# A change to a kernel

A Trainium2 kernel in Tile for eight cores. Each change is traced through the code before it is run; then its result is given, and at the end why.

## The inputs

From the reference program:

~~~python
D_MODEL = 2048
BATCH = 1
SEQ = 1024
DEPTH = 1
ATTN_HEAD_DIM = 64
ATTN_WIDTH = D_MODEL // 2
ATTN_HEADS = ATTN_WIDTH // ATTN_HEAD_DIM
ATTN_KV_HEADS = ATTN_HEADS // 4
ATTN_GROUP = ATTN_HEADS // ATTN_KV_HEADS
ATTN_KV_COLS = ATTN_KV_HEADS * ATTN_HEAD_DIM
WINDOW = 128
BLOCK = 128
HALO = -(-WINDOW // BLOCK)
N_BUCKETS = 32
MAX_DISTANCE = 128
RET_WIDTH = D_MODEL - ATTN_WIDTH
RET_HEADS = 8
RET_VAL_DIM = RET_WIDTH // RET_HEADS
RET_KEY_DIM = RET_VAL_DIM // 2
RET_QK_COLS = RET_HEADS * RET_KEY_DIM
CHUNK = 128
ROPE_BASE = 10000.0
MIX_WIDTH = ATTN_WIDTH + RET_WIDTH
SPLIT_SIZES = (ATTN_WIDTH, ATTN_KV_COLS, ATTN_KV_COLS, ATTN_WIDTH,
               RET_QK_COLS, RET_QK_COLS, RET_WIDTH, RET_WIDTH)
IN_WIDTH = sum(SPLIT_SIZES)
EPS = 1e-6
kernel_name = 'hymba_swa_retention_block'
_drawn_inputs = setup_float32
def setup_float32(seed: int = 0) -> dict:
    key = jax.random.key(0)
    ks = jax.random.split(key, 12)
    f32 = jnp.float32
    x = jax.random.normal(ks[0], (BATCH, SEQ, D_MODEL), f32)
    norm_w = 1.0 + 0.02 * jax.random.normal(ks[1], (DEPTH, D_MODEL), f32)
    w_in = jax.random.normal(ks[2], (DEPTH, D_MODEL, IN_WIDTH), f32) * D_MODEL ** -0.5
    attn_sink = 0.5 * jax.random.normal(ks[3], (DEPTH, ATTN_HEADS), f32)
    rel_bias = 0.1 * jax.random.normal(ks[4], (N_BUCKETS, ATTN_HEADS), f32)
    attn_out_norm_w = 1.0 + 0.02 * jax.random.normal(ks[5], (DEPTH, ATTN_WIDTH), f32)
    scales = jnp.log(2.0 ** (5.0 + jnp.arange(RET_HEADS, dtype=f32)) - 1.0)
    ret_decay_fwd = scales[None] + 0.05 * jax.random.normal(ks[6], (DEPTH, RET_HEADS), f32)
    ret_decay_bwd = scales[None] + 0.05 * jax.random.normal(ks[7], (DEPTH, RET_HEADS), f32)
    ret_gn_w = 1.0 + 0.02 * jax.random.normal(ks[8], (DEPTH, RET_WIDTH), f32)
    w_out = jax.random.normal(ks[9], (DEPTH, MIX_WIDTH, D_MODEL), f32) * MIX_WIDTH ** -0.5
    final_norm_w = 1.0 + 0.02 * jax.random.normal(ks[10], (D_MODEL,), f32)
    return {'x': x, 'norm_w': norm_w, 'w_in': w_in, 'attn_sink': attn_sink,
            'rel_bias': rel_bias, 'attn_out_norm_w': attn_out_norm_w,
            'ret_decay_fwd': ret_decay_fwd, 'ret_decay_bwd': ret_decay_bwd,
            'ret_gn_w': ret_gn_w, 'w_out': w_out, 'final_norm_w': final_norm_w}
def setup_float32(seed=0):
    import zlib
    import numpy as np
    out = dict(_drawn_inputs(seed))
    spreads = {}
    factors = {'attn_sink': 8.0, 'attn_out_norm_w': 7.398, 'ret_gn_w': 8.0, 'final_norm_w': 2.863}
    for name, (base, spread) in spreads.items():
        noise = np.random.default_rng([zlib.crc32(name.encode()), seed]).standard_normal(out[name].shape)
        drawn = base * np.exp(spread * noise) if base else spread * noise
        out[name] = __import__('jax').numpy.asarray(drawn.astype(out[name].dtype))
    for name, factor in factors.items():
        out[name] = (out[name] * factor).astype(out[name].dtype)
    return out
def setup_inputs():
    return {k: jnp.asarray(v).astype(jnp.bfloat16) for k, v in setup_float32(0).items()}
~~~

## The kernel

This version passes the check below. Parts that the changes do not touch are left out, as marked.

~~~python
import math
import ml_dtypes
import numpy as np
from concourse import bass, mybir
from concourse.kernels.custom_comms.operand import DstId, remote_transfer
from concourse.libnrt import (
    PhysicalAddress,
    get_dma_mask_from_physical,
    logical_to_physical_core_id as l2p,
)
F32 = mybir.dt.float32
BF = mybir.dt.bfloat16
ALU = mybir.AluOpType
ACTF = mybir.ActivationFunctionType
POOL = mybir.EngineType.Pool
GROUPS = [list(range(8))]
EPS = 1e-6
NEG = -1e30
ORDER = [1, 2, 0, 3]
def input_shard_spec():
    g = ("core_b", "hbm")
    return {
# ... lines 23 to 68 left out
def _rope_table():
    inv = (np.float32(10000.0) ** (-np.arange(0, 64, 2, dtype=np.float32) / np.float32(64))).astype(np.float32)
    ang = (np.arange(1024, dtype=np.float32)[:, None] * inv[None, :]).astype(np.float32)
    t = np.zeros((2, 4, 128, 2, 64), np.float32)
    cos = np.cos(ang).reshape(2, 4, 128, 32)
    sin = np.sin(ang).reshape(2, 4, 128, 32)
    t[:, :, :, 0, 0::2] = cos
    t[:, :, :, 0, 1::2] = cos
    t[:, :, :, 1, 0::2] = sin
    t[:, :, :, 1, 1::2] = -sin
    return t.transpose(0, 2, 1, 3, 4).reshape(256, 512).copy()
def _core_table():
    t = np.zeros((8, 128, 2), np.float32)
    t[:4, :, 0] = NEG
    t[4:, :, 1] = NEG
    return t.reshape(1024, 2)
def kernel(tc, ins, outs):
# ... lines 86 to 90 left out
    t_core = nc.inline_tensor(_core_table(), name="tab_core")
    pid_s = nc.sync.partition_id()
    pid_a = nc.scalar.partition_id()
    g_s, g_a = pid_s % 4, pid_a % 4
    is0 = pid_s == 0
    with (
        tc.sbuf_pool(name="const", bufs=1) as K,
        tc.sbuf_pool(name="work", bufs=2) as W,
        tc.psum_pool(name="ps", bufs=1) as PS,
        tc.tile_pool(name="dr", bufs=1, space=bass.MemoryType.DRAM) as DR,
    ):
        xo = K.tile([128, 4, 512], BF, name="xo")
        xs = ins["x"][:]
        cbf = K.tile([128, 768], BF, name="cbf")
        cf = K.tile([128, 276], F32, name="cf")
        rope = K.tile([128, 4, 2, 64], F32, name="rope")
        lrm = K.tile([128, 2], F32, name="lrm")
        nwb = K.tile([128, 4], BF, name="nwb")
        w0f = K.tile([128, 16, 257], F32, name="w0")
        w0 = w0f[:].bitcast(BF)
        w1 = K.tile([128, 16, 384], BF, name="w1")
        w2 = K.tile([128, 16, 512], BF, name="w2")
        wo = K.tile([128, 16, 512], BF, name="wo")
        par = K.tile([128, 512], BF, name="par")
        fnw = K.tile([128, 512], BF, name="fnw")
        snk = K.tile([128, 4], BF, name="snk")
        dec = K.tile([128, 4], BF, name="dec")
        rb = K.tile([33, 4], BF, name="rb")
        w_in = ins["w_in"][:][0]
        win_w = w_in.rearrange("(j i p) c -> i p j c", j=4, i=4, p=128)
        win_k = w_in.rearrange("(k p) c -> p k c", p=128)
        w0v = w0[:, :, 0:512].rearrange("p (j i) c -> i p j c", i=4)
        def cols(base, width, gg):
            return bass.ds(gg * width + base, width)
        def bcast(ap, n, parts):
            return bass.AP(tensor=ap.tensor, offset=ap.offset, ap=[[0, parts], [1, n]])
        def w0load(i, e=None):
            ee, gg = (nc.sync, g_s) if e is None else (e, g_a)
            nc.sync.dma_start(out=w0v[i][:, :, 256:512], in_=win_w[i][:, :, cols(3584, 256, g_s)])
            ee.dma_start(out=w0v[i][:, :, 128:192], in_=win_w[i][:, :, cols(1024, 64, gg)])
            nc.sync.dma_start(out=w0v[i][:, :, 0:128], in_=win_w[i][:, :, cols(3072, 128, g_s)])
            ee.dma_start(out=w0v[i][:, :, 192:256], in_=win_w[i][:, :, cols(1280, 64, gg)])
        dv = dec[:].rearrange("p (h d) -> d p h", d=2)
        xv = xs[0].rearrange("(c p) k -> p c k", p=128)
        nc.sync.dma_start(out=xo[:, :, 0:256], in_=xv[:, :, 0:256])
        nc.scalar.dma_start(out=cbf[:, 0:256], in_=t_bf[:][:, 0:256])
        nc.sync.dma_start(out=nwb[:], in_=ins["norm_w"][:][0, :].rearrange("(i p) -> p i", p=128))
        nc.sync.dma_start(out=xo[:, :, 256:512], in_=xv[:, :, 256:512])
        w0load(0, nc.scalar)
        w0load(1)
        nc.sync.dma_start(out=rb[0:32, :], in_=ins["rel_bias"][:])
        nc.sync.dma_start(out=cbf[0:33, 256:768], in_=t_bf[:][0:33, 256:768])
        nc.sync.dma_start(out=dv[0], in_=bcast(ins["ret_decay_fwd"][:], 2, 128))
        nc.sync.dma_start(out=dv[1], in_=bcast(ins["ret_decay_bwd"][:], 2, 128))
        w0load(2)
        w0load(3)
        nc.sync.dma_start(out=rope[:].rearrange("p a b c -> p (a b c)"),
                          in_=t_rope[:][bass.ds((pid_s // 4) * 128, 128), :])
        ident = cbf[:, 0:128]
        flip = cbf[:, 128:256]
        xT = [K.tile([128, 4, 512], BF, name=f"xT{i}") for i in range(4)]
        stin = K.tile([128, 4, 4], F32, name="stin")
        kT = K.tile([128, 2, 768], BF, name="kT")
        vh = K.tile([128, 2, 64], BF, name="vh")
        E = K.tile([128, 2, 128], F32, name="E")
        AGR = [K.tile([128, 4, 128], F32, name=f"AGR{c}") for c in range(4)]
        AGA = [K.tile([128, 4, 129], F32, name=f"AGA{c}") for c in range(4)]
        xTf = K.tile([128, 4, 257], F32, name="xTf")
        xTo = xTf[:].bitcast(BF)
        nc.gpsimd.memset(xTf[:, :, 256:257], 0.0)
        FT = [xTf[:]] + [K.tile([128, 4, 257], F32, name=f"FT{c}")[:] for c in range(1, 4)]
        FT += [w0f[:, 4 * c:4 * c + 4, :] for c in range(4)]
        nc.gpsimd.memset(w0f[:, :, 256:257], 0.0)
        nc.gpsimd.memset(kT[:, 0, 0:128], 0.0)
        nc.gpsimd.memset(kT[:, 0, 640:768], 0.0)
        nc.gpsimd.memset(vh[:], 0.0)
        nc.gpsimd.memset(E[:], 0.0)
        QZ = [K.tile([128, 3, 2, 128], BF, name=f"QZ{n}") for n in range(2)]
        def arms(fn):
            for arm in tc.SwitchCoreId([POOL]):
                base = arm.logical - arm.logical % 8
                fn(arm, base, arm.logical % 8)
        def dst_of(arm, base, r):
            return PhysicalAddress.from_phys(l2p(base + r, arm.node_id_4))
        def group_send(cc, sends, local=None):
            def f(arm, base, me):
                half, g = me // 4, me % 4
                for sem, dst, src in sends:
                    ts = []
                    for j in range(4):
                        pa = dst_of(arm, base, half * 4 + j)
                        ts.append(remote_transfer(
                            dst_ids=[DstId(rid=pa.rid, pnc=pa.pnc)], dma_engine_mask=0xF << (4 * j),
                            remote_sem=sem.sem, src=src, dst=dst(g)))
                    cc.remote_dma_fused(ts, local_sem=local)
                if local is not None:
                    cc.wait_inc(local, 16 * len(sends), acquire_for_writing=[src for _, _, src in sends],
                                block_collective=True)
            arms(f)
        with tc.manual_schedule(engines={mybir.EngineType.PE, mybir.EngineType.DVE, mybir.EngineType.Activation, mybir.EngineType.SP, POOL}):
            nc.vector.memset(rb[32:33, :], 1.0)
            L = K.tile([128, 4, 2, 128], F32, name="L")
# ... lines 193 to 195 left out
            nw = K.tile([128, 4], F32, name="nw")
            nc.vector.tensor_copy(nw[:], nwb[:])
            ss = K.tile([128, 4], F32, name="ss")
            junk = K.tile([128, 512], BF, name="junk")
            junk2 = K.tile([128, 512], BF, name="junk2")
            def xtr(i, lo, hi, tag):
                pt = PS.tile([128, hi - lo, 128], BF, name=f"xt{i}{lo}", tag=tag, bufs=2)
                for c in range(lo, hi):
                    nc.tensor.transpose(pt[:, c - lo, :], xo[:, c, i * 128:(i + 1) * 128], ident)
                return pt
            def xev(pt, i, lo, hi, eng="v"):
                o, a = xTo[:, i, lo * 128:hi * 128], pt[:].rearrange("p c t -> p (c t)")
                if eng == "v":
                    nc.vector.tensor_scalar(out=o, in0=a, scalar1=nw[:, i:i + 1], scalar2=None, op0=ALU.mult)
                else:
                    nc.scalar.activation(out=o, in_=a, func=ACTF.Copy, scale=nw[:, i:i + 1])
            def xss(c):
                nc.vector.tensor_tensor_reduce(out=junk[:], in0=xo[:, c, :], in1=xo[:, c, :], scale=1.0, scalar=0.0,
                                               op0=ALU.mult, op1=ALU.add, accum_out=ss[:, c:c + 1])
            zz = K.tile([128, 1], F32, name="zz")
            nc.vector.memset(zz[:], 0.0)
# ... lines 217 to 223 left out
            for c in (2, 3):
                nc.scalar.activation(out=junk2[:], in_=xo[:, c, :], func=ACTF.Square, accum_out=ss[:, c:c + 1])
            xss(0)
            xss(1)
            xev(x1, 1, 0, 4)
            x3 = xtr(3, 0, 4, "s")
            xev(x2, 2, 0, 4)
            xev(x3, 3, 0, 4)
            nc.vector.memset(FT[3], 0.0)
            nc.scalar.dma_start(out=cf[:], in_=t_f32[:])
            nc.scalar.dma_start(out=snk[:], in_=bcast(ins["attn_sink"][:], 4, 128))
            nc.scalar.dma_start(out=lrm[:], in_=t_core[:][bass.ds(pid_a * 128, 128), :])
            with tc.collective(replica_groups=GROUPS, sems=9,
                               shared_outs=[t[:] for t in xT] + [stin[:], kT[:], vh[:], E[:]]) as cc:
                sends = [(cc.sems[0], lambda g: xT[0][:, g, 0:256], xTo[:, 0, 0:256]),
                         (cc.sems[8], lambda g: xT[0][:, g, 256:512], xTo[:, 0, 256:512])]
                sends += [(cc.sems[i], lambda g, i=i: xT[i][:, g, :], xTo[:, i, 0:512]) for i in range(1, 4)]
                sends.append((cc.sems[4], lambda g: stin[:, g, :], ss[:]))
                group_send(cc, sends, local=cc.sems[7])
                cc.wait_inc(cc.sems[0], 16, acquire=[xT[0][:, :, 0:256]])
                cc.wait_inc(cc.sems[8], 16, acquire=[xT[0][:, :, 256:512]])
                for i in range(1, 4):
                    cc.wait_inc(cc.sems[i], 16, acquire=[xT[i][:]])
                cc.wait_inc(cc.sems[4], 16, acquire=[stin[:]])
                p0 = [PS.tile([128, 512], F32, name=f"p0_{c}", tag=("mm", "o", "r", "mm")[c], bufs=(2, 1, 1, 2)[c]) for c in range(4)]
                def g0(i, order):
                    for c in order:
                        for j in range(4):
                            nc.tensor.matmul(p0[c][:], lhsT=xT[i][:, j, c * 128:(c + 1) * 128], rhs=w0[:, 4 * j + i, 0:512],
                                             start=(i == 0 and j == 0), stop=(i == 3 and j == 3))
                warm = PS.tile([128, 512], F32, name="warm", tag="s", bufs=2)
                for c in range(7):
                    nc.tensor.matmul(warm[:], lhsT=ident, rhs=xo[:, c % 4, :], start=True, stop=True)
                g0(0, range(4))
                g0(1, range(4))
                for k in (0, 8):
                    nc.sync.dma_start(out=w1[:, k:k + 8, 0:256], in_=win_k[:, k:k + 8, cols(0, 256, g_s)])
                    nc.sync.dma_start(out=w1[:, k:k + 8, 256:384], in_=win_k[:, k:k + 8, cols(2560, 128, g_s)])
                pe = PS.tile([4, 512], F32, name="pe", tag="s", bufs=2)
                nc.tensor.matmul(pe[:], lhsT=rb[:], rhs=cbf[0:33, 256:768], start=True, stop=True)
                ext = K.tile([4, 512], BF, name="ext")
                dext = DR.tile([4, 512], BF, name="dext")
                brev = K.tile([128, 4, 384], BF, name="brev")
                dap = dext[:]
                ab = K.tile([128, 4], F32, name="ab")
                rl = K.tile([128, 4], F32, name="rl")
                lg = K.tile([128, 6], F32, name="lg")
# ... lines 271 to 275 left out
                rst = K.tile([128, 4], F32, name="rst")
                rst8 = K.tile([128, 4], F32, name="rst8")
                rsth = K.tile([128, 4], F32, name="rsth")
                mh = cf[:, 269:270]
                nc.vector.tensor_reduce(out=rst[:], in_=stin[:].rearrange("p s c -> p c s"),
                                        axis=mybir.AxisListType.X, op=ALU.add)
                nc.vector.tensor_scalar(out=rst[:], in0=rst[:], scalar1=1.0 / 2048, scalar2=EPS, op0=ALU.mult, op1=ALU.add)
                nc.gpsimd.tensor_tensor(out=rst[:], in0=rst[:], in1=mh.to_broadcast([128, 4]), op=ALU.pow)
                nc.vector.tensor_scalar(out=rst8[:], in0=rst[:], scalar1=0.125, scalar2=None, op0=ALU.mult)
                nc.vector.tensor_scalar(out=rsth[:], in0=rst[:], scalar1=0.5, scalar2=None, op0=ALU.mult)
                nc.vector.tensor_copy(ext[:], pe[:])
                nc.sync.dma_start(out=dext[:], in_=ext[:])
                nc.sync.dma_start(out=brev[:], in_=bass.AP(tensor=dap.tensor, offset=dap.offset,
                                                             ap=[[1, 128], [512, 4], [1, 384]]))
                nc.sync.dma_start(out=w2[:, 0:8, 0:256], in_=win_k[:, 0:8, cols(1536, 256, g_s)])
                nc.sync.dma_start(out=w2[:, 0:8, 256:512], in_=win_k[:, 0:8, cols(4608, 256, g_s)])
                nc.sync.dma_start(out=w2[:, 8:16, 0:256], in_=win_k[:, 8:16, cols(1536, 256, g_s)])
                nc.sync.dma_start(out=w2[:, 8:16, 256:512], in_=win_k[:, 8:16, cols(4608, 256, g_s)])
                nc.sync.dma_start(out=par[:, 0:256], in_=bcast(ins["attn_out_norm_w"][:], 256, 128))
                nc.sync.dma_start(out=par[:, 256:512], in_=bcast(ins["ret_gn_w"][:], 256, 128))
                nc.sync.dma_start(out=fnw[:], in_=bcast(ins["final_norm_w"][:], 512, 128))
                nc.vector.tensor_tensor(out=lg[:, 0:4], in0=ab[:], in1=rl[:], op=ALU.add)
                nc.vector.tensor_scalar(out=lg[:, 0:4], in0=lg[:, 0:4], scalar1=-1.0, scalar2=None, op0=ALU.mult)
                lgv = lg[:, 0:4].rearrange("p (h d) -> d p h", d=2)
                nc.vector.tensor_scalar(out=lg[:, 4:6], in0=lgv[0], scalar1=cf[:, 270:271], scalar2=None, op0=ALU.mult)
                nc.vector.scalar_tensor_tensor(out=lg[:, 4:6], in0=lgv[1], scalar=cf[:, 271:272], in1=lg[:, 4:6],
                                               op0=ALU.mult, op1=ALU.add)
                dk = K.tile([128, 8], F32, name="dk")
# ... lines 304 to 306 left out
                ce = K.tile([128, 2, 5], F32, name="ce")
# ... lines 308 to 310 left out
                nc.scalar.activation(out=ce[:], in_=ce[:], func=ACTF.Exp)
                g0(2, range(4))
                g0(3, (0, 3))
                g0(3, (1, 2))
                vav = K.tile([128, 4, 320], BF, name="vav")
                T = K.tile([128, 2, 128], F32, name="T")
                def rope_op(ps, sc, c, nm, n=2):
                    t1 = W.tile([128, 2, 64], F32, name="t1" + nm)
                    t2 = W.tile([128, 2, 64], F32, name="t2" + nm)
                    r = W.tile([128, 2, 64], BF, name="r" + nm, bufs=n)
                    v = ps.rearrange("p (h e) -> p h e", h=2)
                    for t, s in ((t1, 0), (t2, 1)):
                        nc.vector.scalar_tensor_tensor(
# ... lines 324 to 329 left out
                def decay_op(r, d, nm, n=2):
                    o = W.tile([128, 2, 2, 64], BF, name=nm, bufs=n)
                    for h in range(2):
                        nc.gpsimd.tensor_tensor(
                            out=o[:, h], in0=r[:, h, :].unsqueeze(1).to_broadcast([128, 2, 64]),
                            in1=d[:, 2 * h:2 * h + 2].unsqueeze(2).to_broadcast([128, 2, 64]), op=ALU.mult)
                    return o
                kds = {}
                def kpost(c):
                    ps = p0[c]
                    s1 = rst[:, c:c + 1]
                    kr = rope_op(ps[:, 0:128], rst8[:, c:c + 1], c, "k", 4)
                    nc.scalar.activation(out=vav[:, c, :], in_=ps[:, 192:512], func=ACTF.Copy, scale=s1)
                    kk = W.tile([128, 2, 64], BF, name="kk", bufs=4)
                    nc.scalar.activation(out=kk[:], in_=ps[:, 128:192].unsqueeze(1).to_broadcast([128, 2, 64]),
                                         func=ACTF.Copy, scale=s1)
                    kds[c] = kk, kr, decay_op(kr, dk[:, 0:4], "kd", 4)
                def kt(c):
                    kk, kr, kd = kds[c]
                    tr = PS.tile([128, 2, 128], BF, name="ktr", tag="tr", bufs=2)
                    nc.tensor.transpose(tr[:, 0, :], kk[:].rearrange("p a b -> p (a b)"), ident)
                    nc.tensor.transpose(tr[:, 1, :], kr[:].rearrange("p a b -> p (a b)"), ident)
                    nc.scalar.copy(kT[:, :, (c + 1) * 128:(c + 2) * 128], tr[:])
                kvt = {}
                def kv(n):
                    kvt[n] = t = PS.tile([128, 2, 2, 128], F32, name="kv", tag="ro"[n], bufs=1)
                    for i, sl in enumerate(((0, 3), (1, 2))[n]):
                        for d in range(2):
                            c = (sl, 3 - sl)[d]
                            for h in range(2):
                                nc.tensor.matmul(t[64 * d:64 * d + 64, i, h, :], lhsT=kds[c][2][:, h, d, :],
                                                 rhs=vav[:, c, 64 + 128 * h:192 + 128 * h], start=True, stop=True)
                def kvs(sl):
                    return kvt[sl in (1, 2)][:, sl > 1]
                def st_(sl):
                    if sl == 0:
                        nc.scalar.copy(L[:, 1], kvs(0))
                        return
                    for h in range(2):
                        dst = L[:, sl + 1, h, :] if sl < 3 else T[:, h, :]
                        nc.vector.scalar_tensor_tensor(out=dst, in0=L[:, sl, h, :], scalar=ce[:, h, 4:5],
                                                       in1=kvs(sl)[:, h, :], op0=ALU.mult, op1=ALU.add)
                sp = K.tile([128, 2, 128], F32, name="sp")
                G = {c: {} for c in range(8)}
                St = K.tile([128, 4, 2, 128], BF, name="St")
                def g1mm(c, part):
                    if part == 0:
                        G[c]["p1"] = PS.tile([128, 384], F32, name="p1", tag="mm", bufs=2)
                    for k in range(8 * part, 8 * part + 8):
                        nc.tensor.matmul(G[c]["p1"][:], lhsT=xT[k % 4][:, k // 4, c * 128:(c + 1) * 128], rhs=w1[:, k, :],
                                         start=k == 0, stop=k == 15)
                def g1post(c):
                    if True:
                        ps = G[c]["p1"]
                        qr = rope_op(ps[:, 256:384], rst[:, c:c + 1], c, "q")
                        qd = decay_op(qr, dk[:, 4:8], "qd")
                        qa = W.tile([128, 256], BF, name="qa")
                        nc.scalar.activation(out=qa[:], in_=ps[:, 0:256], func=ACTF.Copy, scale=rst8[:, c:c + 1])
                        G[c]["q"] = qa, qr, qd
                def qt(c):
                    qa, qr, qd = G[c]["q"]
                    tr = PS.tile([128, 5, 128], BF, name="qtr", tag="tr", bufs=2)
                    for n, a in enumerate([qa[:, 0:128], qa[:, 128:256], qr[:].rearrange("p a b -> p (a b)"),
                                           qd[:, 0].rearrange("p a b -> p (a b)"), qd[:, 1].rearrange("p a b -> p (a b)")]):
                        nc.tensor.transpose(tr[:, n, :], a, ident)
                    G[c]["qtr"] = tr
                def qtpost(c):
                    tr = G[c]["qtr"]
                    qz = G[c]["qz"] = QZ[ORDER.index(c) % 2]
                    G[c]["qd"] = qdT = W.tile([128, 2, 128], BF, name="qdT")
                    for e in range(2):
                        nc.scalar.activation(out=qz[:, :, e, :], in_=tr[:, 0:3, :], func=ACTF.Copy, scale=cf[:, 270 + e:271 + e])
                    nc.scalar.copy(qdT[:], tr[:, 3:5, :])
                def g2mm(c, part):
                    if part == 0:
                        G[c]["p2"] = PS.tile([128, 512], F32, name="p2", tag="mm", bufs=2)
                    ps = G[c]["p2"]
                    for k in range(8 * part, 8 * part + 8):
                        nc.tensor.matmul(ps[:], lhsT=xT[k % 4][:, k // 4, c * 128:(c + 1) * 128], rhs=w2[:, k, :],
                                         start=k == 0, stop=k == 15)
                def g2post(c):
                    if True:
                        ps = G[c]["p2"]
                        th = W.tile([128, 512], F32, name="th")
                        gs = W.tile([128, 512], F32, name="gs")
                        sc = rsth[:, c:c + 1]
                        nc.vector.scalar_tensor_tensor(out=gs[:], in0=ps[:], scalar=sc, in1=par[:], op0=ALU.mult, op1=ALU.mult)
                        nc.scalar.activation(out=th[:], in_=ps[:], func=ACTF.Tanh, scale=sc)
                        G[c]["gt"] = gs
                        G[c]["th"] = th
                def gt_(c):
                    gs, th = G[c]["gt"], G[c]["th"]
                    nc.vector.scalar_tensor_tensor(out=gs[:], in0=th[:], scalar=1.0, in1=gs[:], op0=ALU.add, op1=ALU.mult)
                def sc_(c, hp):
                    g = G[c]
                    if hp == 0:
                        for n in ("mx", "nm", "sm"):
                            g[n] = W.tile([128, 4], F32, name=n)
                    S = [PS.tile([128, 384], F32, name="S", tag="s", bufs=2) for _ in range(2)]
                    for e in range(2):
                        nc.tensor.matmul(S[e][:], lhsT=g["qz"][:, hp, e, :], rhs=kT[:, 0, c * 128:c * 128 + 384], start=True, stop=True)
                    g["S", hp] = S
                def scpost(c, hp):
                    g = G[c]
                    bt = {0: biasL, 3: biasR}.get(c, bias)
                    P = g["P", hp] = W.tile([128, 2, 384], BF, name="P")
                    sbs = []
                    for e in range(2):
                        h = 2 * hp + e
                        sb = W.tile([128, 384], F32, name="sb", bufs=3)
                        sbs.append(sb)
                        nc.vector.tensor_tensor_reduce(out=sb[:], in0=g["S", hp][e][:], in1=bt[:, h, :], scale=1.0,
                                                       scalar=sink[:, h:h + 1], op0=ALU.add, op1=ALU.max,
# ... lines 443 to 449 left out
                def es_(c):
                    g = G[c]
                    g["es"] = es = W.tile([128, 4], F32, name="es")
                    nc.vector.tensor_tensor(out=es[:], in0=sink[:], in1=g["nm"][:], op=ALU.add)
                    nc.scalar.activation(out=es[:], in_=es[:], func=ACTF.Exp)
                def rd_(c):
                    g = G[c]
                    g["rd"] = rd = W.tile([128, 4], F32, name="rd")
                    nc.vector.tensor_tensor(out=rd[:], in0=g["es"][:], in1=g["sm"][:], op=ALU.add)
                    nc.vector.reciprocal(rd[:], rd[:])
                def ptr(c, hp):
                    g = G[c]
                    tr = PS.tile([128, 6, 128], BF, name="ptr", tag="tr", bufs=2)
                    for e in range(2):
                        for b in range(3):
                            nc.tensor.transpose(tr[:, 3 * e + b, :], g["P", hp][:, e, b * 128:(b + 1) * 128], ident)
                    g["ptr", hp] = tr
                def ptpost(c, hp):
                    g = G[c]
                    g["PT", hp] = W.tile([128, 6, 128], BF, name="PT")
                    nc.scalar.copy(g["PT", hp][:], g["ptr", hp][:])
                def pv(c, hp):
                    g = G[c]
                    if hp == 0:
                        g["o"] = PS.tile([128, 4, 64], F32, name="ao", tag="o", bufs=1)
                    o = g["o"]
                    for e in range(2):
                        for b in range(3):
                            blk = c + b - 1
                            v = vh[:, 0, :] if blk < 0 else vh[:, 1, :] if blk > 3 else vav[:, blk, 0:64]
                            nc.tensor.matmul(o[:, 2 * hp + e, :], lhsT=g["PT", hp][:, 3 * e + b, :], rhs=v,
                                             start=b == 0, stop=b == 2)
                def oa_(c):
                    g = G[c]
                    g["oa"] = oa = W.tile([128, 4, 64], F32, name="oa")
                    nc.vector.tensor_tensor(out=oa[:], in0=g["o"][:], in1=g["rd"][:].unsqueeze(2).to_broadcast([128, 4, 64]), op=ALU.mult)
                    g["pay"] = pay = W.tile([128, 129], F32, name="pay")
                    nc.scalar.activation(out=junk[:, 0:256], in_=oa[:].rearrange("p a b -> p (a b)"), func=ACTF.Square, scale=1.0 / 32,
                                         accum_out=pay[:, 128:129])
                def state(c):
                    if c == 1:
                        for h in range(2):
                            for d in range(2):
                                p = slice(64 * d, 64 * d + 64)
                                nc.vector.scalar_tensor_tensor(out=St[p, c, h, :], in0=E[p, h, :], scalar=ce[p, h, c:c + 1],
                                                               in1=L[p, (c, 3 - c)[d], h, :], op0=ALU.mult, op1=ALU.add)
                        return
                    for h in range(2):
                        nc.gpsimd.tensor_scalar(out=sp[:, h, :], in0=E[:, h, :], scalar1=ce[:, h, c:c + 1],
                                                scalar2=None, op0=ALU.mult)
                    for d in range(2):
                        p = slice(64 * d, 64 * d + 64)
                        nc.gpsimd.tensor_tensor(out=St[p, c], in0=sp[p], in1=L[p, (c, 3 - c)[d]], op=ALU.add)
                def rs_(c):
                    g = G[c]
                    S = PS.tile([128, 2, 128], F32, name="Sr", tag="r", bufs=1)
                    PR = g["PR"] = W.tile([128, 2, 128], BF, name="PR")
                    nc.tensor.matmul(S[:].rearrange("p a b -> p (a b)"), lhsT=kT[:, 1, (c + 1) * 128:(c + 2) * 128],
                                     rhs=g["qz"][:, 2].rearrange("p a b -> p (a b)"), start=True, stop=True)
                    g["Sr"] = S
                def rspost(c):
                    nc.vector.tensor_tensor(out=G[c]["PR"][:], in0=G[c]["Sr"][:], in1=DT[:], op=ALU.mult)
                def ro_(c):
                    g = G[c]
                    ro = PS.tile([128, 2, 128], F32, name="ro", tag="r", bufs=1)
                    for h in range(2):
                        nc.tensor.matmul(ro[:, h, :], lhsT=g["PR"][:, h, :], rhs=vav[:, c, 64 + 128 * h:192 + 128 * h],
                                         start=True, stop=False)
                        nc.tensor.matmul(ro[:, h, :], lhsT=g["qd"][:, h, :], rhs=St[:, c, h, :], start=False, stop=True)
                    g["ro"] = ro
                def ropost(c):
                    g = G[c]
                    ro = g["ro"]
                    bs = W.tile([128, 2, 6], F32, name="bs")
                    g["mv"] = mv = W.tile([128, 2, 2], F32, name="mv")
                    g["rs"] = rs = W.tile([128, 2], F32, name="rs")
                    for h in range(2):
                        nc.vector.bn_stats(out=bs[:, h, :], in_=ro[:, h, :])
                    for h in range(2):
                        nc.vector.bn_aggr(out=mv[:, h, :], in_=bs[:, h, :])
                    nc.vector.tensor_scalar(out=rs[:], in0=mv[:, :, 1], scalar1=EPS, scalar2=None, op0=ALU.add)
                    nc.gpsimd.tensor_tensor(out=rs[:], in0=rs[:], in1=mh.to_broadcast([128, 2]), op=ALU.pow)
                def rn_(c):
                    g = G[c]
                    g["rn"] = rn = W.tile([128, 2, 128], F32, name="rn")
                    for h in range(2):
                        nc.vector.tensor_scalar(out=rn[:, h, :], in0=g["ro"][:, h, :], scalar1=g["mv"][:, h, 0:1],
                                                scalar2=g["rs"][:, h:h + 1], op0=ALU.subtract, op1=ALU.mult)
                def mixr(c):
                    g = G[c]
                    g["mr"] = mx = W.tile([128, 256], BF, name="mr")
                    nc.vector.tensor_tensor(out=mx[:], in0=g["rn"][:].rearrange("p a b -> p (a b)"), in1=g["gt"][:, 256:512], op=ALU.mult)
                def mixa(c):
                    g = G[c]
                    g["ma"] = mx = W.tile([128, 256], BF, name="ma")
                    nc.vector.tensor_tensor(out=mx[:], in0=g["oa"][:].rearrange("p a b -> p (a b)"), in1=g["gt"][:, 0:256], op=ALU.mult)
                def mt(c, w):
                    g = G[c]
                    tr = PS.tile([128, 2, 128], BF, name="mtr", tag="tr", bufs=2)
                    for t in range(2):
                        nc.tensor.transpose(tr[:, t, :], g["m" + w][:, t * 128:(t + 1) * 128], ident)
                    if w == "r":
                        g["payr"] = W.tile([128, 128], F32, name="payr")
                    p = g["payr"] if w == "r" else g["pay"]
                    nc.scalar.copy(p[:, 0:128].bitcast(BF), tr[:].rearrange("p a b -> p (a b)"))
                kpost(0)
# ... lines 556 to 558 left out
                bias = K.tile([128, 4, 384], BF, name="bias")
                biasL = K.tile([128, 4, 384], BF, name="biasL")
                biasR = K.tile([128, 4, 384], BF, name="biasR")
                def flips(hs):
                    for h in hs:
                        pb = PS.tile([128, 384], F32, name="pb", tag="s", bufs=2)
                        nc.tensor.matmul(pb[:], lhsT=flip, rhs=brev[:, h, :], start=True, stop=True)
                        (nc.scalar.copy if h % 2 else nc.vector.tensor_copy)(bias[:, h, :], pb[:])
                g1mm(1, 0)
                kt(0)
# ... lines 569 to 574 left out
                DT = K.tile([128, 2, 128], F32, name="DT")
# ... lines 576 to 581 left out
                sink = K.tile([128, 4], F32, name="sink")
# ... lines 583 to 591 left out
                st_(3)
                def halo(arm, base, me):
                    pa = dst_of(arm, base, me ^ 4)
                    m = get_dma_mask_from_physical(l2p(base + me, arm.node_id_4), l2p(base + (me ^ 4), arm.node_id_4))
                    kw = dict(pid=pa.pnc, routing_id=pa.rid, dma_engine_mask=m)
                    if me < 4:
                        cc.remote_dma(kT[:, 0, 0:128], kT[:, 0, 512:640], remote_sem=cc.sems[5], **kw)
                        cc.remote_dma(vh[:, 0, :], vav[:, 3, 0:64], remote_sem=cc.sems[5], **kw)
                        cc.remote_dma(E[0:64], T[0:64], remote_sem=cc.sems[6], **kw)
                    else:
                        cc.remote_dma(kT[:, 0, 640:768], kT[:, 0, 128:256], remote_sem=cc.sems[5], **kw)
                        cc.remote_dma(vh[:, 1, :], vav[:, 0, 0:64], remote_sem=cc.sems[5], **kw)
                        cc.remote_dma(E[64:128], T[64:128], remote_sem=cc.sems[6], **kw)
                arms(halo)
                cc.wait_inc(cc.sems[5], 16, acquire=[kT[:, 0, 0:128], kT[:, 0, 640:768], vh[:]])
                cc.wait_inc(cc.sems[6], 8, acquire=[E[:]])
                nc.gpsimd.memset(wo[0:1, 0, 0:1], 0.0)
                nc.sync.dma_start(out=wo[:], in_=ins["w_out"][:][0].rearrange("(k p) c -> p k c", p=128))
                flips((2, 3))
                g1mm(2, 1)
# ... lines 612 to 614 left out
            def op(c, w, lo=0, hi=8):
                a = (AGR if w == "R" else AGA)[c][:].bitcast(BF)
                if lo == 0:
                    G[c][w] = PS.tile([128, 512], F32, name=w, tag="mm", bufs=2)
                for n in range(lo, hi):
                    j, o = n // 2, (n % 2) * 128
                    nc.tensor.matmul(G[c][w][:], lhsT=a[:, j, o:o + 128], rhs=wo[:, (8 if w == "R" else 0) + n, :],
                                     start=n == 0, stop=n == 7)
            def opr(c):
                G[c]["y"] = y = W.tile([128, 512], F32, name="y")
                nc.vector.tensor_tensor(out=y[:], in0=G[c]["R"][:], in1=xo[:, c, :], op=ALU.add)
            def opst(c):
                G[c]["sa"] = sa = W.tile([128, 1], F32, name="sa")
                st = W.tile([128, 4], F32, name="st")
                nc.vector.tensor_tensor_reduce(out=st[:], in0=AGA[c][:, :, 128:129].rearrange("p s o -> p (s o)"), in1=cf[:, 272:276],
                                               scale=1.0, scalar=EPS, op0=ALU.mult, op1=ALU.add, accum_out=sa[:])
                nc.gpsimd.tensor_tensor(out=sa[:], in0=sa[:], in1=mh, op=ALU.pow)
            def opa(c):
                opa1(c)
                opa2(c)
            def opa1(c):
                y, sa = G[c]["y"], G[c]["sa"]
                nc.vector.scalar_tensor_tensor(out=y[:], in0=G[c]["A"][:], scalar=sa[:], in1=y[:], op0=ALU.mult, op1=ALU.add)
            def opa2(c):
                y = G[c]["y"]
                G[c]["pf"] = pf = W.tile([128, 257], F32, name="pf")
                G[c]["pe"] = pe = W.tile([128, 1], F32, name="pe")
                nc.scalar.activation(out=junk[:], in_=y[:], func=ACTF.Square, scale=2048.0 ** -0.5, accum_out=pf[:, 256:257])
                nc.vector.tensor_tensor(out=pf[:, 0:256].bitcast(BF), in0=y[:], in1=fnw[:], op=ALU.mult)
                nc.vector.tensor_scalar(out=pe[:], in0=pf[:, 256:257], scalar1=EPS, scalar2=None, op0=ALU.add)
                fsend(c, pf)
            def fstat(b):
                f = FT[b]
                lo = 1 if b < 4 else 0
                sa = W.tile([128, 1], F32, name="sf", bufs=4)
                st = W.tile([128, 4], F32, name="stf")
                nc.vector.tensor_tensor_reduce(out=st[:, lo:4], in0=f[:, lo:4, 256:257].rearrange("p s o -> p (s o)"),
                                               in1=cf[:, 272 + lo:276], scale=1.0, scalar=G[b]["pe"][:] if lo else EPS,
                                               op0=ALU.mult, op1=ALU.add, accum_out=sa[:])
                nc.gpsimd.tensor_tensor(out=sa[:], in0=sa[:], in1=mh, op=ALU.pow)
                G[b]["sf"] = sa
# ... lines 656 to 658 left out
                def dve(lo, hi):
                    src = f[:, lo:hi, :]
                    if b < 4 and lo == 0:
                        src = G[b]["pf"][:, 0:256].bitcast(BF).unsqueeze(1)
                    nc.vector.tensor_scalar(out=f[:, lo:hi, :], in0=src, scalar1=sa[:], scalar2=None, op0=ALU.mult)
                def act(lo, hi):
                    nc.scalar.activation(out=f[:, lo:hi, :], in_=f[:, lo:hi, :], func=ACTF.Copy, scale=sa[:])
                def dma(lo, hi):
                    nc.sync.dma_start(
                        out=out[0, b * 128:(b + 1) * 128, 512 * lo:512 * hi].rearrange("p (a c) -> p a c", a=hi - lo),
                        in_=f[:, lo:hi, :], cond=is0)
# ... lines 670 to 684 left out
            with tc.collective(replica_groups=GROUPS, sems=16,
                               shared_outs=[t[:] for t in AGR] + [t[:] for t in AGA] + FT) as c2:
                def fsend(c, pf):
                    def f(arm, base, me):
                        b = (me // 4) * 4 + c
                        pa = dst_of(arm, base, 0)
# ... lines 691 to 694 left out
                        if me == 0:
                            c2.wait_entry_barrier(synchronizes=[FT[c], FT[4 + c]])
                            tot = [0, 0]
                            for r in range(1, 8):
                                m = get_dma_mask_from_physical(l2p(base + r, arm.node_id_4), l2p(base, arm.node_id_4))
                                tot[r // 4] += bin(m).count("1")
                            c2.wait_inc(c2.sems[4 + c], tot[0], acquire=[FT[c]])
                            c2.wait_inc(c2.sems[8 + c], tot[1], acquire=[FT[4 + c]])
                    arms(f)
                def send(c, w):
                    dst = (AGR if w == "r" else AGA)[c]
                    sem = c2.sems[c if w == "r" else 12 + c]
                    group_send(c2, [(sem, lambda g: dst[:, g, :], G[c]["payr" if w == "r" else "pay"][:])])
                    c2.wait_inc(sem, 16, acquire=[dst[:]])
                g2mm(1, 0)
                sc_(1, 1)
# ... lines 711 to 879 left out
~~~

## The check

Each version is built for the chip and then run in the instruction-level simulator with its race detector on. The run must end, and the outputs must be finite and agree with the reference within bounds. A version can fail by a data race, a semaphore race, a deadlock, NaN or inf, wrong values, a read of memory that it has not written, or a refusal by the build. The simulator fills memory that was never written with NaN and refuses most reads of bytes that still belong to an earlier tile. Tile gives a tile its slot at its first write; tiles of one tag take their slots in the order in which the code first writes them, while other ready work may be reordered; a deadlock over slots is found when the kernel is built.

## Change 1, to the kernel above

~~~diff
--- before.py
+++ after.py
@@ -117,19 +117,20 @@
         dec = K.tile([128, 4], BF, name="dec")
         rb = K.tile([33, 4], BF, name="rb")
         w_in = ins["w_in"][:][0]
-        win_w = w_in.rearrange("(j i p) c -> i p j c", j=4, i=4, p=128)
-        win_k = w_in.rearrange("(k p) c -> p k c", p=128)
-        w0v = w0[:, :, 0:512].rearrange("p (j i) c -> i p j c", i=4)
         def cols(base, width, gg):
             return bass.ds(gg * width + base, width)
         def bcast(ap, n, parts):
             return bass.AP(tensor=ap.tensor, offset=ap.offset, ap=[[0, parts], [1, n]])
-        def w0load(i, e=None):
-            ee, gg = (nc.sync, g_s) if e is None else (e, g_a)
-            nc.sync.dma_start(out=w0v[i][:, :, 256:512], in_=win_w[i][:, :, cols(3584, 256, g_s)])
-            ee.dma_start(out=w0v[i][:, :, 128:192], in_=win_w[i][:, :, cols(1024, 64, gg)])
-            nc.sync.dma_start(out=w0v[i][:, :, 0:128], in_=win_w[i][:, :, cols(3072, 128, g_s)])
-            ee.dma_start(out=w0v[i][:, :, 192:256], in_=win_w[i][:, :, cols(1280, 64, gg)])
+        def wload(e, dst, r, base, width):
+            g = (g_s if e is nc.sync else g_a)
+            row = ((pid_s if e is nc.sync else pid_a) + r) % 4 * 512
+            e.dma_start(out=dst, in_=w_in[bass.ds(row, 512), cols(base, width, g)].rearrange("(i p) c -> p i c", p=128))
+        def w0load(r, e=nc.sync):
+            k = slice(4 * r, 4 * r + 4)
+            wload(nc.sync, w0[:, k, 256:512], r, 3584, 256)
+            wload(e, w0[:, k, 128:192], r, 1024, 64)
+            wload(nc.sync, w0[:, k, 0:128], r, 3072, 128)
+            wload(e, w0[:, k, 192:256], r, 1280, 64)
         dv = dec[:].rearrange("p (h d) -> d p h", d=2)
         xv = xs[0].rearrange("(c p) k -> p c k", p=128)
         nc.sync.dma_start(out=xo[:, :, 0:256], in_=xv[:, :, 0:256])
@@ -148,7 +149,8 @@
                           in_=t_rope[:][bass.ds((pid_s // 4) * 128, 128), :])
         ident = cbf[:, 0:128]
         flip = cbf[:, 128:256]
-        xT = [K.tile([128, 4, 512], BF, name=f"xT{i}") for i in range(4)]
+        xTo = K.tile([128, 4, 512], BF, name="xTo")
+        xT = [xTo] + [K.tile([128, 4, 512], BF, name=f"xT{r}") for r in range(1, 4)]
         stin = K.tile([128, 4, 4], F32, name="stin")
         kT = K.tile([128, 2, 768], BF, name="kT")
         vh = K.tile([128, 2, 64], BF, name="vh")
@@ -156,7 +158,6 @@
         AGR = [K.tile([128, 4, 128], F32, name=f"AGR{c}") for c in range(4)]
         AGA = [K.tile([128, 4, 129], F32, name=f"AGA{c}") for c in range(4)]
         xTf = K.tile([128, 4, 257], F32, name="xTf")
-        xTo = xTf[:].bitcast(BF)
         nc.gpsimd.memset(xTf[:, :, 256:257], 0.0)
         FT = [xTf[:]] + [K.tile([128, 4, 257], F32, name=f"FT{c}")[:] for c in range(1, 4)]
         FT += [w0f[:, 4 * c:4 * c + 4, :] for c in range(4)]
@@ -233,32 +234,41 @@
             nc.scalar.dma_start(out=cf[:], in_=t_f32[:])
             nc.scalar.dma_start(out=snk[:], in_=bcast(ins["attn_sink"][:], 4, 128))
             nc.scalar.dma_start(out=lrm[:], in_=t_core[:][bass.ds(pid_a * 128, 128), :])
-            with tc.collective(replica_groups=GROUPS, sems=9,
-                               shared_outs=[t[:] for t in xT] + [stin[:], kT[:], vh[:], E[:]]) as cc:
-                sends = [(cc.sems[0], lambda g: xT[0][:, g, 0:256], xTo[:, 0, 0:256]),
-                         (cc.sems[8], lambda g: xT[0][:, g, 256:512], xTo[:, 0, 256:512])]
-                sends += [(cc.sems[i], lambda g, i=i: xT[i][:, g, :], xTo[:, i, 0:512]) for i in range(1, 4)]
-                sends.append((cc.sems[4], lambda g: stin[:, g, :], ss[:]))
-                group_send(cc, sends, local=cc.sems[7])
-                cc.wait_inc(cc.sems[0], 16, acquire=[xT[0][:, :, 0:256]])
-                cc.wait_inc(cc.sems[8], 16, acquire=[xT[0][:, :, 256:512]])
-                for i in range(1, 4):
-                    cc.wait_inc(cc.sems[i], 16, acquire=[xT[i][:]])
+            with tc.collective(replica_groups=GROUPS, sems=8,
+                               shared_outs=[t[:] for t in xT[1:]] + [stin[:], kT[:], vh[:], E[:]]) as cc:
+                def xsend(arm, base, me):
+                    half, g = me // 4, me % 4
+                    for r in range(1, 4):
+                        pa = dst_of(arm, base, half * 4 + (g - r) % 4)
+                        cc.remote_dma_fused([remote_transfer(
+                            dst_ids=[DstId(rid=pa.rid, pnc=pa.pnc)], dma_engine_mask=0xF << (4 * i),
+                            remote_sem=cc.sems[r].sem, src=xTo[:, i, :], dst=xT[r][:, i, :]) for i in range(4)],
+                            local_sem=cc.sems[7])
+                    ts = []
+                    for j in range(4):
+                        pa = dst_of(arm, base, half * 4 + j)
+                        ts.append(remote_transfer(dst_ids=[DstId(rid=pa.rid, pnc=pa.pnc)], dma_engine_mask=0xF << (4 * j),
+                                                  remote_sem=cc.sems[4].sem, src=ss[:], dst=stin[:, g, :]))
+                    cc.remote_dma_fused(ts, local_sem=cc.sems[7])
+                    cc.wait_inc(cc.sems[7], 16 * 4, acquire_for_writing=[xTo[:], ss[:]], block_collective=True)
+                arms(xsend)
+                for r in range(1, 4):
+                    cc.wait_inc(cc.sems[r], 16, acquire=[xT[r][:]])
                 cc.wait_inc(cc.sems[4], 16, acquire=[stin[:]])
                 p0 = [PS.tile([128, 512], F32, name=f"p0_{c}", tag=("mm", "o", "r", "mm")[c], bufs=(2, 1, 1, 2)[c]) for c in range(4)]
-                def g0(i, order):
+                def g0(r, order):
                     for c in order:
-                        for j in range(4):
-                            nc.tensor.matmul(p0[c][:], lhsT=xT[i][:, j, c * 128:(c + 1) * 128], rhs=w0[:, 4 * j + i, 0:512],
-                                             start=(i == 0 and j == 0), stop=(i == 3 and j == 3))
+                        for i in range(4):
+                            nc.tensor.matmul(p0[c][:], lhsT=xT[r][:, i, c * 128:(c + 1) * 128], rhs=w0[:, 4 * r + i, 0:512],
+                                             start=(r == 0 and i == 0), stop=(r == 3 and i == 3))
                 warm = PS.tile([128, 512], F32, name="warm", tag="s", bufs=2)
-                for c in range(7):
+                for c in range(4):
                     nc.tensor.matmul(warm[:], lhsT=ident, rhs=xo[:, c % 4, :], start=True, stop=True)
                 g0(0, range(4))
                 g0(1, range(4))
-                for k in (0, 8):
-                    nc.sync.dma_start(out=w1[:, k:k + 8, 0:256], in_=win_k[:, k:k + 8, cols(0, 256, g_s)])
-                    nc.sync.dma_start(out=w1[:, k:k + 8, 256:384], in_=win_k[:, k:k + 8, cols(2560, 128, g_s)])
+                for r in range(4):
+                    wload(nc.sync, w1[:, 4 * r:4 * r + 4, 0:256], r, 0, 256)
+                    wload(nc.sync, w1[:, 4 * r:4 * r + 4, 256:384], r, 2560, 128)
                 pe = PS.tile([4, 512], F32, name="pe", tag="s", bufs=2)
                 nc.tensor.matmul(pe[:], lhsT=rb[:], rhs=cbf[0:33, 256:768], start=True, stop=True)
                 ext = K.tile([4, 512], BF, name="ext")
@@ -287,10 +297,9 @@
                 nc.sync.dma_start(out=dext[:], in_=ext[:])
                 nc.sync.dma_start(out=brev[:], in_=bass.AP(tensor=dap.tensor, offset=dap.offset,
                                                              ap=[[1, 128], [512, 4], [1, 384]]))
-                nc.sync.dma_start(out=w2[:, 0:8, 0:256], in_=win_k[:, 0:8, cols(1536, 256, g_s)])
-                nc.sync.dma_start(out=w2[:, 0:8, 256:512], in_=win_k[:, 0:8, cols(4608, 256, g_s)])
-                nc.sync.dma_start(out=w2[:, 8:16, 0:256], in_=win_k[:, 8:16, cols(1536, 256, g_s)])
-                nc.sync.dma_start(out=w2[:, 8:16, 256:512], in_=win_k[:, 8:16, cols(4608, 256, g_s)])
+                for r in range(4):
+                    wload(nc.sync, w2[:, 4 * r:4 * r + 4, 0:256], r, 1536, 256)
+                    wload(nc.sync, w2[:, 4 * r:4 * r + 4, 256:512], r, 4608, 256)
                 nc.sync.dma_start(out=par[:, 0:256], in_=bcast(ins["attn_out_norm_w"][:], 256, 128))
                 nc.sync.dma_start(out=par[:, 256:512], in_=bcast(ins["ret_gn_w"][:], 256, 128))
                 nc.sync.dma_start(out=fnw[:], in_=bcast(ins["final_norm_w"][:], 512, 128))
@@ -376,7 +385,7 @@
                     if part == 0:
                         G[c]["p1"] = PS.tile([128, 384], F32, name="p1", tag="mm", bufs=2)
                     for k in range(8 * part, 8 * part + 8):
-                        nc.tensor.matmul(G[c]["p1"][:], lhsT=xT[k % 4][:, k // 4, c * 128:(c + 1) * 128], rhs=w1[:, k, :],
+                        nc.tensor.matmul(G[c]["p1"][:], lhsT=xT[k // 4][:, k % 4, c * 128:(c + 1) * 128], rhs=w1[:, k, :],
                                          start=k == 0, stop=k == 15)
                 def g1post(c):
                     if True:
@@ -405,7 +414,7 @@
                         G[c]["p2"] = PS.tile([128, 512], F32, name="p2", tag="mm", bufs=2)
                     ps = G[c]["p2"]
                     for k in range(8 * part, 8 * part + 8):
-                        nc.tensor.matmul(ps[:], lhsT=xT[k % 4][:, k // 4, c * 128:(c + 1) * 128], rhs=w2[:, k, :],
+                        nc.tensor.matmul(ps[:], lhsT=xT[k // 4][:, k % 4, c * 128:(c + 1) * 128], rhs=w2[:, k, :],
                                          start=k == 0, stop=k == 15)
                 def g2post(c):
                     if True:
~~~

### Trace

**1. The diff, hunk by hunk.**
- a) `win_w`, `win_k` and `w0v` go. `wload` slices `w_in` at row `(pid + r) % 4 * 512`, and `w0load(r)` fills `w0[:, 4r:4r+4, ...]`.
- b) A new tile `xTo` [128,4,512] BF stands as `xT[0]`; `xT1`..`xT3` remain.
- c) `xTo = xTf[:].bitcast(BF)` goes. `xTf` stays as `FT[0]`.
- d) The first collective has 8 semaphores instead of 9 and a new `xsend`. `group_send` is not used here.
- e) `g0` indexes `xT[r][:, i]` with `w0[:, 4r+i]`; warm-up drops from 7 matmuls to 4.
- f) `w1` and `w2` load in four row blocks. `g1mm` and `g2mm` use `xT[k // 4][:, k % 4]`.

**2. Do weight rows match the x blocks?** Core g holds columns 512g..512g+511 of x, block i being columns 128i..128i+127 of them, as `xo[:, c, i*128:(i+1)*128]` shows. The old pairing put core j's block i with row (4j+i)*128+p. Now slot 4r+i holds rows ((g+r)%4)*512 + 128i + p. For g=3, r=0 gives 1536, r=1 gives 0, r=3 gives 1024, and row+512 never exceeds 2048. For pid 7, (7+1)%4 = 0, the same as g=3. So slot r must hold x from core (g+r)%4.

**3. Does the send put it there?** Sender g aims at `half * 4 + (g - r) % 4`, with `dst=xT[r][:, i, :]`. Receiver h=(g-r)%4 has (h+r)%4 = g. For g=0, r=1 the receiver is 3, whose slot 1 is core 0. For g=2, r=3 the receiver is 3, whose slot 3 is (3+3)%4 = 2. The pairing holds. `g1mm` at k=0, 7, 15 reads xT[0][:,0], xT[1][:,3], xT[3][:,3] with w slots 0, 7, 15: consistent. `g0` starts at r=0,i=0 and stops at r=3,i=3, one group per bank as before; the calls run r=0,1,2,3 for every c.

**4. Semaphore values.** Each r has one sender to a given core, four transfers with masks `0xF << (4 * i)`, so 4*4 = 16, matching `cc.wait_inc(cc.sems[r], 16, ...)`. For stin four senders give 4 each, 16 in all. The local count is three x sends plus one stin send, 16*4 = 64, as waited. The old 16*6 counted six sends. Indices in use are 1..7, within `sems=8`; `sems[5]` and `sems[6]` still serve the halo and no wait on index 0 or 8 remains in the printed collective. Each r has its own semaphore, so one wait cannot be met by another transfer. Closed.

**5. Is slot 0 ordered?** `xT[0]` is `xTo`, written by `xev` on VectorE or ScalarE through `o = xTo[:, i, lo*128:hi*128]`. `g0(0, ...)` reads it under the same tile, so the local writer-reader dependency is tracked. Remote sends only read it. It is not in `shared_outs`, and no peer writes it. Blocks 1 to 3 are written by printed `xev` calls; the calls for block 0 lie in left-out lines 217 to 223, unchanged.

**6. Weight loads.** `w0load(0, nc.scalar)` uses `pid_a` for the scalar queue and `pid_s` for sync. Widths cover 0:128, 128:192, 192:256 and 256:512 in each slot, so columns 0:512 of all 16 slots of `w0` are written. `w1` gets 0:256 and 256:384, `w2` gets 0:256 and 256:512, for all 16. The destination partitions stay in dim 0. Source rows are a register offset in DRAM; as with the existing column offset, the partition rule of the Trainium skill concerns the SBUF side and is kept.

**7. Space.** Before, four `xT` tiles and `xTf`; now `xTo`, three `xT` tiles and `xTf`. Bytes are equal.

**8. Who writes `xTf` now?** Formerly `xev` wrote columns 0:512 in BF of all four blocks, which is F32 columns 0:256 of `FT[0]`. The memset `nc.gpsimd.memset(xTf[:, :, 256:257], 0.0)` covers only the last column. After hunk c the first writer has moved to another tile. Does anything else fill `FT[0]`?

On core 0, peers 1 to 3 send into `FT[c]` and the wait is `c2.wait_inc(c2.sems[4 + c], tot[0], acquire=[FT[c]])`. Slot 0 comes from `pf` in `dve`. So core 0 is covered.

On cores 1 to 7, `pa = dst_of(arm, base, 0)` sends everything to core 0; nothing arrives in their own `FT[0]`. The wait stands under `if me == 0:`.

**9. Do cores 1 to 7 read it?** In the final scaling, `dve` takes `src = f[:, lo:hi, :]` and `act` takes `in_=f[:, lo:hi, :]`; neither carries a condition. Only `dma` has `cond=is0`. So these engine instructions run on all eight cores. For b=0, slots 1 to 3 must be scaled to produce the output, and they are read from `xTf` columns 0:256. The calls in 670 to 684 and the header in 656 to 658 are left out, but the printed bodies contain no core test.

`fstat(0)` reads only column 256, which the memset wrote. The other buffers show the need: `nc.vector.memset(FT[3], 0.0)` initialises a whole buffer that core 0 receives anyway, while FT[4..7] alias `w0f`, filled by the weight loads plus their own column memset. `FT[0]` used to be filled as `xTo`.

**10. Could an omitted line fill it?** Lines 217 to 223 predate the change. There, filling `FT[0]` would have overwritten the transposed x if placed after its `xev`, and would have been redundant before it. The diff adds no fill. On cores 1 to 7 the scaling therefore reads never-written bytes, which hold NaN.

**11. Weighing.** The rotation, counts, ordering and space all close. The remaining fault does not depend on the schedule: cores 1 to 7 scale `FT[0]` slots 1 to 3 with nothing written in columns 0:256. Core 0's output would be right, but the run is expected to stop at that read. NaN from the scaling is the same event under another name; an unwritten read is its cause and comes first.

Verdict before the run: it reads memory that it has not written, or goes out of bounds (chance of passing: 10 in 100).

### Result

The version read memory that it had not written, or went out of bounds.

~~~text
concourse.bass_interp.WorkerFailure: Worker process crashed during simulation: 3 (exit code 1), 5 (exit code 1), 6 (exit code 1), 7 (exit code 1)
Worker 3 raised RuntimeError: Attempt to read data for sbuf tensor xTf_165 (id: 37) accessed memory that's uninitialized
(The other workers' errors are in this exception's `raised`, and on stderr.)
~~~

## Trying a fix

Steps 8 and 9 found this: `xTf_165` is `xTf`, alias `FT[0]`, and workers 3, 5, 6 and 7 are among the cores that receive nothing there. A repair can initialise columns 0:256; widening the existing one-column memset does so at its allocation, before any send.

~~~diff
--- before.py
+++ after.py
@@ -159,5 +159,5 @@
         AGA = [K.tile([128, 4, 129], F32, name=f"AGA{c}") for c in range(4)]
         xTf = K.tile([128, 4, 257], F32, name="xTf")
-        nc.gpsimd.memset(xTf[:, :, 256:257], 0.0)
+        nc.gpsimd.memset(xTf[:], 0.0)
         FT = [xTf[:]] + [K.tile([128, 4, 257], F32, name=f"FT{c}")[:] for c in range(1, 4)]
         FT += [w0f[:, 4 * c:4 * c + 4, :] for c in range(4)]
~~~

The memset now writes all 257 columns of all four slots on every core, so the scaling reads zeros where no peer writes. On core 0 it is traced before `tc.collective` opens `c2` with `FT` in `shared_outs`, which orders the peers' writes behind it. No space or semaphore count changes. The risk left is a second fault in the new x exchange or in a left-out line; steps 2 to 7 closed the printed parts. Chance of passing: 88 in 100.

The patched version passed the check.

The run confirms that writing columns 0:256 of `xTf` clears the uninitialized read and that no second fault shows in the simulator; the patched version was not run on a chip. The memset only quiets the check: core 0's output is as before, and, by the printed bodies, the other cores now scale zeros in slots 1 to 3, which `cond=is0` discards. No part of the change is given up. Guarding the scaling by core is another possible place, but its header is left out.

## Why change 1 failed

The rule that decides the case comes from the check: never-written memory holds NaN and most reads of it are refused, even for a result that is later discarded. Before the change, `xTo = xTf[:].bitcast(BF)` protected the scaling, because the `xev` writes filled the same bytes on every core.

On a chip (not run) the other cores would scale leftover bytes, and `cond=is0` discards the result, so by the code only the checker objects.

The trace in hindsight. Step 8 decided it by asking who writes `xTf` once the alias is gone, and step 9 supplied the reader that runs on cores other than 0. Both hold. Recounted: 4*4 = 16 per rotation, 16*4 = 64 local against 16*6 before, and receiver (2-3)%4 = 3.

Step 9 leaned on a left-out scaling header and left-out calls, and step 10 on left-out fills. The message and the one-line repair settle that a core other than 0 reads bytes of `xTf` that no left-out line fills, though not which instruction reads them. The pass of the patched version also bears out, in the simulator only, the rotation, counts and ordering of steps 2 to 6.

To carry over. When a change splits an aliased tile in two, list every later reader of the old storage, under each of its names, on every core and check that each byte it reads still has a writer, including cores whose result is discarded.
